# A change to a kernel

A Trainium2 kernel in raw Bass. Each change is traced through the code before it is run; then its result is given, and at the end why.

## The inputs

From the reference program:

~~~python
D_MODEL = 1024
BATCH = 1
SEQ = 256
DEPTH = 2
HEAD_DIM = 64
A_HEADS = 8
B_HEADS = 4
C_HEADS = 4
A_WIDTH = A_HEADS * HEAD_DIM
B_WIDTH = B_HEADS * HEAD_DIM
C_WIDTH = C_HEADS * HEAD_DIM
MIX_WIDTH = A_WIDTH + B_WIDTH + C_WIDTH
MOBA_BLOCK = 256
MOBA_TOPK = 3
MOBA_QCHUNK = 128
RET_CHUNK = 256
MLSTM_CHUNK = 128
PAD_MULT = 256
CONV_K = 4
RMS_EPS = 1e-6
HEAD_NORM_EPS = 1e-5
ROPE_BASE = 10000.0
SPLIT_SIZES = [A_WIDTH] * 4 + [B_WIDTH] * 4 + [C_WIDTH] * 5 + [C_HEADS, C_HEADS]
N_IN = sum(SPLIT_SIZES)
CTX_LEN = 256
GRID_W = 64
NA_HEADS = 6
NA_WIN_H = 8
NA_WIN_W = 16
NA_QBLK_W = 16
NA_KBLK_W = NA_QBLK_W + NA_WIN_W
SW_HEADS = 6
SW_KV_HEADS = 2
SW_WINDOW = 128
SW_BLOCK = 128
CONV_DIM = 256
CONV_WIDTH = 31
D_FF = 2816
EPS = 1e-6
NEG_INF = -1e30
N_BRANCH = 3
N_MOD = 9
A_DIM = NA_HEADS * HEAD_DIM
B_Q_DIM = SW_HEADS * HEAD_DIM
B_KV_DIM = SW_KV_HEADS * HEAD_DIM
IN_DIM = 3 * A_DIM + B_Q_DIM + 2 * B_KV_DIM + 2 * CONV_DIM + N_BRANCH * D_MODEL
def setup_inputs(seed=0):
    out = dict(first_inputs(seed))
    for name, value in second_inputs(seed + 1).items():
        if name != "x":
            out[name + "_2"] = value
    return out
def setup_inputs(seed=0):
    import zlib
    import numpy as np
    out = dict(_drawn_inputs(seed))
    spreads = {}
    factors = {'conv_b': 4.732,
     'ret_norm_w': 5.351,
     'mlstm_norm_w': 6.667,
     'b_gate_2': 8.0,
     'na_rpb_2': 8.0,
     'sw_sink_2': 8.0,
     'conv_dw_b_2': 6.837,
     'conv_ln_g_2': 3.577,
     'conv_ln_b_2': 8.0}
    for name, (base, spread) in spreads.items():
        noise = np.random.default_rng([zlib.crc32(name.encode()), seed]).standard_normal(out[name].shape)
        drawn = base * np.exp(spread * noise) if base else spread * noise
        out[name] = __import__('jax').numpy.asarray(drawn.astype(out[name].dtype))
    for name, factor in factors.items():
        out[name] = (out[name] * factor).astype(out[name].dtype)
    return out
~~~

## The kernel

This version passes the check below. Parts that the changes do not touch are left out, as marked.

~~~python
import concourse.bass as bass
from concourse import mybir
DEPTH = 2
D = 1024
NR = 5
NS = 3
HELD = 3
PARTS = {f: ((0, 8), (8, 6), (14, 8)) if f == 0 else ((0, 6), (6, 8), (14, 8)) for f in (0, 2, 3, 5)}
DENSE_BANKS = (0, 1, 2)
X_, C_ = 0, 1
NORMS = ((0, X_), (1, X_), (3, C_), (2, X_), (3, X_), (4, C_), (4, X_), (5, C_), (5, X_), (6, C_), (6, X_), (7, C_),
         (7, X_), (8, X_), (9, X_))
# ... lines 13 to 23 left out
        self.kind, self.l, self.i, self.bank, self.before, self.c0, self.n = kind, l, i, bank, before, c0, n
        self.halves = range(c0 // 256, (c0 + n + 255) // 256)
        self.cols = slice(c0, c0 + n)
def mix(**steps):
    out = []
    for name, n in steps.items():
        if name == "D":
            n *= 2
        out += [((2 * i + 1) / (2 * n), name) for i in range(n)]
    return [name for _, name in sorted(out, key=lambda x: x[0])]
def plan():
    U, S, T, order = [], [], [], []
    in_bank, ropes, att = {}, {}, {}
    turn = [0]
    def tile(kind, l, i, n, bank=None, c0=0):
        if bank is None:
            bank = DENSE_BANKS[turn[0] % len(DENSE_BANKS)]
            turn[0] += 1
        T.append(Tile(kind, l, i, bank, in_bank.get(bank), c0, n))
        in_bank[bank] = len(T) - 1
        return len(T) - 1
# ... lines 45 to 52 left out
    def feat(w, l, c0, nt, kind, buf, stage, n, i0=0, halves=None):
        us = [(unit((w, l, 0, 8, ((c0 + 128 * i, c0 + 128 * i + 128),)), "f", buf, stage), kind, l, i0 + i) for i in range(nt)]
        if halves:
            passes(us, halves)
        else:
            for u in us:
                passes([u], ((0, n),))
# ... lines 60 to 65 left out
    def pairs(w, l, k0, kt, kind, buf, stage, kb, n, i0=0, nu=4):
        for i in range(i0, i0 + 2 * nu, 2):
            S.append(Step(unit((w, l, k0, kt, ((128 * i, 128 * i + 256),)), "f", buf, stage, kb), 0, n,
                          [tile(kind, l, i, n), tile(kind, l, i + 1, n)]))
# ... lines 70 to 74 left out
    NORM = ["N"] * 10
    for l in range(DEPTH):
        order += ["0"] + (NORM if l else ["S", "S", "N", "H", "H"] + NORM[1:])
        feat("w_in", l, 3072, 4, "cp", "H1", l, 256)
        tokm("w_in", l, ((3584, 3840), (4352, 4360)), (3, 3, 2), "vcg", "H1", l, 2)
        order += mix(D=7, E=2) if l else mix(D=7)
        order += ["Q"] if l else ["K"]
        feat("w_in", l, 2048, 4, "pj", "H1", l, 256, 12)
        tokm("w_in", l, ((3840, 4096), (2560, 2816)), (2, 2, 2, 2), "cobv", "H1", l, 2)
        order += mix(D=8, M=8, E=1)
        feat("w_in", l, 2816, 2, "silu", "H1", l, 256, 16)
        order += mix(D=2, M=2, T=2)
# ... lines 87 to 123 stand in the diff
    order += mix(D=4) + ["1"]
    first = hidden(0, 0, "1", 2, PARTS[0][0][1] - 2)
    ctx(12)
    order += ["D", "D", "N"]
    order += ["D", "D", "N"]
    order += ["D", "N", "N", "D", "N", "N"] * 2
    order += ["D", "D", "N"]
    order += ["D", "D", "N"]
    order += ["D", "N", "D", "N"] + ["D", "N", "D", "N", "N"] * 2
    order += ["D"] * 6
    BORDER = ["("]
    BORDER += ["D", "V", "N", "D", "N", "V"]
    BORDER += ["D", "H", "N", "N", "D", "S", "N", "V"]
    BORDER += ["D", "H", "N", "N", "D", "N", "V"]
    BORDER += ["D", "N", "N", "S", "N", "H", "D", "N"]
    BORDER += ["D", "N", "N", "S", "D", "V", "N", "N"]
    BORDER += ["D", "N", "V", "D", "N", "N"]
    BORDER += ["D", "V", "N", "D"] + [")"] + ["D"] * 4
    def ffn(f, l, name, n, w, before, after):
        halves = BOTH if n == 512 else None
        alone = 2 * PARTS[0][0][1] if f == 0 else 0
        for h, (j0, nj) in enumerate(PARTS[f]):
# ... lines 146 to 159 left out
        out = mix(D=alone, E=5) if alone else []
        nd -= before + after + alone
        return out + (mix(D=nd, E=w) if w else mix(D=nd))
# ... lines 163 to 266 left out
    order = out + ["V"] * (len(S) - n["V"])
# ... lines 268 to 271 left out
    def inc(self, *name):
        self.n += 1
        self.value[name] = self.n
        return self.sem, 1
    def same(self, *name):
        self.value[name] = self.n
    def at(self, *name):
        if not self.sealed:
            return self.sem, 0
        return self.sem, self.value[name]
# ... lines 282 to 284 left out
    def wait_ge(self, sem, value):
        if value > self.had.get(sem.name, 0):
            self.e.wait_ge(sem, value)
            self.had[sem.name] = value
class Counting:
    def then_inc(self, *a):
        return self
# ... lines 292 to 295 left out
def program(nc, t, out):
# ... lines 297 to 301 left out
    U, S, T, order, ROPE, ATT = plan()
# ... lines 303 to 308 left out
    CST = sb("CST", [128, 5 * 128 + 64])
    IDN, TRI, ROT, CAU, CAT = (CST[:, 128 * i:128 * i + 128] for i in range(5))
# ... lines 311 to 315 left out
    MR = sb("MR", [128, 2, 16])
    MOD = sb("MOD", [128, DEPTH, 9, 8, 2])
# ... lines 318 to 320 left out
    def at(name, off, shape, d=f32):
        return nc.alloc_sbuf_tensor_at(name, shape, d, offset=R0 + int(off * K))
# ... lines 323 to 326 left out
    NT = at("NT", 126.5, [128, 2, 512])
    SS = at("SS", 130.5, [128, 512])
    SQ = at("SQ", 132.5, [128, 2, 512])
    DG = at("DG", 136.5, [128, 4, 128])
# ... lines 331 to 334 left out
    AR = at("AR", 114, [128, 2, 1024])
# ... lines 336 to 348 left out
    HN = at("HN", 48.25, [128, 2, 80])
    JK1 = at("JK1", 49, [128, 1024], mybir.dt.bfloat16)
    NT1 = at("NT1", 42.5, [128, 4, 256])
    PJB = at("PJB", 52, [128, 12, 256])
    PJA = at("PJA", 64, [128, 12, 256])
# ... lines 354 to 357 left out
    P1 = at("P1", 99, [128, 2, 384])
# ... lines 359 to 361 left out
    ALI = at("ALI", 103, [128, 384])
    ST1 = at("ST1", 104.5, [128, 256])
# ... lines 364 to 366 left out
    QB = at("QB", 56, [128, 4, 512])
# ... lines 368 to 371 left out
    CV = at("CV", 108.5, [128, 2, 512])
# ... lines 373 to 384 left out
    PS = [nc.alloc_psum_tensor(f"PS{i}", [128, 512], f32) for i in range(8)]
# ... lines 386 to 389 left out
    pd, ad, vd, gd = (signal(f"dense_{e}") for e in ("pe", "act", "dve", "pool"))
    pn, an, vn, gn = (signal(f"norm_{e}") for e in ("pe", "act", "dve", "pool"))
    pm, am, vm, gm = (signal(f"mlstm_{e}") for e in ("pe", "act", "dve", "pool"))
    pr, ar, vr, gr = (signal(f"ret_{e}") for e in ("pe", "act", "dve", "pool"))
    pa, aa, va = (signal(f"att1_{e}") for e in ("pe", "act", "dve"))
# ... lines 395 to 411 left out
    def half(x, h):
        return x[64 * (h % 2):64 * (h % 2) + 64]
    def heads(x, w):
        return x.rearrange("p (h d) -> p h d", d=w)
    def slot(f, j):
        return j - max(j0 for j0, _ in PARTS[f] if j0 <= j)
    SHIFT = {3: 0, 4: 3, 5: 6, 6: 0, 7: 3, 8: 6}
    IF = MA[:, 0:16].rearrange("p (a b) -> p a b", b=8)
    F_, I_ = IF[:, :, 4:8], IF[:, :, 0:4]
    m8 = lambda i: MA[:, 16 + 8 * i:24 + 8 * i].rearrange("p (a b) -> p a b", b=4)
    LS, T1, T2, BB, RR, UU, NU_, WI, EM, DN = (m8(i) for i in range(10))
    BL, MS, WS, MX, RHO = (m8(10 + i)[:, 0, :] for i in range(5))
    NUM = NU1[:, 0:260].rearrange("p (h d) -> p h d", d=65)
    SC0, KT, STT = MI, MK[:, 0:256], MK
    def norm_bank(j, s):
        return 3 if (j, s) == (3, C_) else 7 if j == 2 else 6 + s
    LAST1 = max(u for u in range(NU) if U[u].buf == "H1")
    def pj(i):
        return PJA[:, i, :] if i < 12 else PJB[:, i - 12, :]
    ROWS1 = (slice(0, 128), slice(128, 384))
    def jobs2(l):
        return [(p, x) for p in range(3) for x in range(2 if l == DEPTH - 1 else 4)]
    def keys2(x):
        return (2, 2) if x >= 2 else (0, 4)
    def tensor_program(e):
        q = Waits(e)
        def mm(o, l, r, start=True, stop=True):
            return e.matmul(o, l, r, start=start, stop=stop)
        def released(d):
            if d is None:
                return
            kind = T[d].kind
            if kind == "att":
                q.wait_ge(*va.at("yt", T[d].l, T[d].i))
                return
            if kind == "rope":
                q.wait_ge(*vp.at("rt", T[d].l, T[d].i))
                return
            if kind in ("vcg", "cp", "cobv", "pj", "va", "qa", "v2", "qb", "ua", "ub", "gt0", "gt1", "gt2"):
                q.wait_ge(*ad.at("ev", d))
            if kind not in ("cp", "cobv", "pj", "va", "qa", "v2", "qb", "ua", "ub", "gt0", "gt1", "gt2"):
                q.wait_ge(*vd.at("ev", d))
        def operand(un, k, halves):
            l, kk = un.stage, un.kb + k
            if un.buf == "H1":
# ... lines 457 to 466 left out
            if un.buf == "Y1":
                if kk < 4:
                    q.wait_ge(*va.at("y", l, kk))
                elif kk < 6:
                    q.wait_ge(*vr.at("y", l, kk - 4))
# ... lines 472 to 521 left out
        def norm():
            for j, s in NORMS:
                P = PS[norm_bank(j, s)]
                q.wait_ge(*vk.at("one"))
                if (j, s) == (3, C_):
                    q.wait_ge(*vm.at("yt", 1, 1))
# ... lines 528 to 540 left out
                mm(P[:, 0:256], ONE[:, :], DG[:, 2 * s:2 * s + 2, :]).then_inc(*pn.inc("r", j, s))
                for _ in range(9):
                    yield
        def mlstm():
            P = PS[3]
            for l in range(DEPTH):
# ... lines 547 to 550 left out
                mm(P[:, 8:12], ONE[:, :], MA[:, 16:20]).then_inc(*pm.inc("g", l))
                yield
                for c in range(2):
# ... lines 554 to 558 left out
                    mm(P[:, :], ONE[:, :], MI[:, 0, :]).then_inc(*pm.inc("bc", l, c))
# ... lines 560 to 613 left out
                for i in range(2):
                    q.wait_ge(*vm.at("hn", l))
                    if i:
                        q.wait_ge(*vm.at("yt", l, 0))
                    for x in range(2):
                        c = 256 * x + 128 * i
                        y = e.transpose(P[:, 128 * x:128 * x + 128], HC[:, c:c + 128], IDN)
                    y.then_inc(*pm.inc("y", l, i))
                    yield
        def retention():
            PO = PS[7]
            for l in range(DEPTH):
                for i in range(4):
                    P = PS[4 + i % 2]
                    q.wait_ge(*ad.at("pj", l, 12 + i))
                    if i >= 2:
                        q.wait_ge(*vr.at("rt", l, i - 2))
                    mm(P[:, 0:256], ROT, PJB[:, i, :]).then_inc(*pr.inc("ro", l, i))
                    yield
                for h in range(5):
                    if h < 4:
                        P = PS[4 + h % 2]
                        q.wait_ge(*vr.at("ro", l, 3))
                        if h >= 2:
                            q.wait_ge(*vr.at("sc", l, h - 2))
                        kk, qq = half(PJB, h)[:, 2 + h // 2, :], half(PJB, h)[:, h // 2, :]
                        mm(P[:, 0:256], kk[:, 0:128], qq[:, 0:256])
                        mm(P[:, 256:384], kk[:, 128:256], qq[:, 128:256]).then_inc(*pr.inc("sc", l, h))
                    if h > 0:
                        g = h - 1
                        q.wait_ge(*vr.at("sc", l, g))
# ... lines 645 to 647 left out
                        S = PR[:, g % 2, :]
                        mm(PO[:, 64 * g:64 * g + 64], S[:, 0:128], vv(0))
                        mm(PO[:, 256 + 64 * g:320 + 64 * g], S[:, 128:256], vv(0), True, False)
                        mm(PO[:, 256 + 64 * g:320 + 64 * g], S[:, 256:384], vv(1), False, True).then_inc(
                            *pr.inc("pw", l, g))
                    yield
                for _ in range(6):
                    yield
                for i in range(2):
                    P = PS[4 + i]
                    q.wait_ge(*vr.at("hn", l))
                    for x in range(2):
                        c = 256 * x + 128 * i
                        y = e.transpose(P[:, 128 * x:128 * x + 128], YT[:, c:c + 128], IDN)
                    y.then_inc(*pr.inc("y", l, i))
                    yield
# ... lines 664 to 669 stand in the diff
                        released(d.before)
                        P = PS[d.bank]
                        for y in range(2):
                            q.wait_ge(*ad.at("va", l, y))
                            for a in range(2):
                                q.wait_ge(*aa.at("pt", l, j, a))
                                c = 128 * j + 64 * a
# ... lines 677 to 694 stand in the diff
                            q.wait_ge(*va.at("n", l, j, a))
                            if j:
                                q.wait_ge(*aa.at("pt", l, j - 1, a))
                            for y in range(3):
                                z = e.transpose(PS[5 + a][:, 128 * y:128 * y + 128], P1[:, a, 128 * y:128 * y + 128], IDN)
                            z.then_inc(*pa.inc("t", l, j, a))
                    yield
        def attention2():
            for l in range(DEPTH):
                jobs = jobs2(l)
                n = len(jobs)
                for br in range(2):
                    for i in range(n + 2):
                        if i < n:
                            p, x = jobs[i]
                            if i or br:
                                q.wait_ge(*ab.at("exp", l, *((br, i - 1, 1) if i else (0, n - 1, 1))))
                            else:
                                q.wait_ge(*vn.at("h", 4 + 3 * l, 7, 0))
# ... lines 714 to 722 left out
                            for a in range(2):
                                z = mm(PS[4 + a][:, 0:128 * kt], half(Q_, a)[:, 128 * x:128 * x + 128],
                                       half(K_, a)[:, 128 * k0:128 * (k0 + kt)])
                            z.then_inc(*pb.inc("s", l, br, i))
                        j = i - 1
                        if 0 <= j < n:
                            for a in range(2):
# ... lines 730 to 732 left out
                                for y in range(keys2(jobs[j][1])[1]):
                                    z = e.transpose(PS[6 + a][:, 128 * y:128 * y + 128],
                                                    P2[:, 2 * (j % 2) + a, 128 * y:128 * y + 128], IDN)
                                z.then_inc(*pb.inc("t", l, br, j, a))
                        j = i - 2
                        if 0 <= j < n and jobs[j][1] % 2:
# ... lines 739 to 744 left out
                            for y in range(kt):
                                q.wait_ge(*ad.at("v2", l, k0 + y))
                                for a in range(2):
                                    q.wait_ge(*ab.at("pt", l, br, j, a))
                                    c = 128 * p + 64 * a if br == 0 else 384 + 64 * a
                                    z = mm(PS[3][64 * a:64 * a + 64, 0:256], V2[:, k0 + y, c:c + 64], PT2[:, a, y, :], y == 0,
# ... lines 751 to 753 left out
        def rope():
            for l in range(DEPTH):
                nt = 2 if l == DEPTH - 1 else 4
                for i in range(4):
# ... lines 758 to 760 left out
                    mm(PS[x.bank][:, 0:256], ROT, QB[:, i, 0:256]).then_inc(*pp.inc("ro", l, i))
                    yield
        def lnorm():
            for l in range(DEPTH):
                nt = 2 if l == DEPTH - 1 else 4
                for x in range(nt):
                    P = PS[4]
                    q.wait_ge(*ab.at("exp", l, 1, 3 * nt - 1, 1))
# ... lines 769 to 785 left out
        return dict(D=dense(), N=norm(), M=mlstm(), T=retention(), A=attention1(), B=attention2(), P=rope(), L=lnorm())
    def scalar_program(e):
        q = Waits(e)
        def af(o, i, f, scale=1.0, bias=0.0, acc=None):
            if acc is None:
                return e.activation(o, i, f, bias=bias, scale=scale)
            return e.activation(o, i, f, bias=bias, scale=scale, accum_out=acc)
# ... lines 793 to 810 left out
        def evictions():
            silu = [0]
            for e_ in S:
                un = U[e_.u]
                for d in e_.tiles if un.last else ():
# ... lines 816 to 821 left out
                    elif x.kind == "vcg":
                        q.wait_ge(*pd.at("t", d))
                        af(VC[:, i, :, 0:64], heads(P[:, 0:256], 64), ACT.Copy).then_inc(*ad.inc("ev", d))
# ... lines 825 to 830 left out
                    elif x.kind == "pj":
                        q.wait_ge(*pd.at("t", d))
                        af(pj(i), P[:, 0:n], ACT.Copy, scale=0.125 if i < 4 else 1.0).then_inc(*ad.inc("ev", d))
                        ad.same("pj", l, i)
                    elif x.kind == "silu":
# ... lines 836 to 838 left out
                        if s >= 2:
                            q.wait_ge(*vd.at("silu", s - 2))
# ... lines 841 to 877 left out
                    elif x.kind in ("gt0", "gt1", "gt2"):
# ... lines 879 to 883 left out
                        af(MG[:, i % 4, 0:n], P[:, 0:n], ACT.Tanh, scale=0.5,
                           bias=ST2[:, 216 + 8 * br + i:217 + 8 * br + i]).then_inc(*ad.inc("ev", d))
                        ad.same("gt", l, br, i)
                    elif x.kind == "ob2":
                        q.wait_ge(*gd.at("acc", l, 2, i))
# ... lines 889 to 901 left out
        def norm():
            for j, s in NORMS:
# ... lines 904 to 916 left out
                for k in range(8):
# ... lines 918 to 926 left out
                    else:
                        q.wait_ge(*vw.at("mod", (j - 3) // 3, SHIFT[j]))
                        af(H[:, k, c], NT[:, k % 2, c], ACT.Identity,
                           bias=MOD[:, (j - 3) // 3, SHIFT[j], k, s:s + 1]).then_inc(*an.inc("h", j, k, s))
                    yield
        def mlstm():
            for l in range(DEPTH):
# ... lines 934 to 938 left out
                af(T2, T1, ACT.Exp, scale=-1.0).then_inc(*am.inc("g2", l))
                q.wait_ge(*am.at("g2", l))
                q.wait_ge(*vk.at("one"))
                af(T1, T2, ACT.Ln, bias=ONE[:, 0:1]).then_inc(*am.inc("g3", l))
                yield
                yield
                for c in range(2):
# ... lines 946 to 951 left out
                    for h in range(4):
                        i = af(MI[:, 1, 128 * h:128 * h + 128], MJ[:, 0, 128 * h:128 * h + 128], ACT.Exp,
                               bias=NU_[:, c, h:h + 1])
                    i.then_inc(*am.inc("w", l, c))
                    q.wait_ge(*vm.at("mt", l, c))
                    af(EM[:, c, :], DN[:, c, :], ACT.Exp, scale=-1.0).then_inc(*am.inc("em", l, c))
                    if c:
                        q.wait_ge(*vm.at("wi0", l))
                        af(WI[:, c, :], WI[:, c, :], ACT.Exp).then_inc(*am.inc("wi", l))
# ... lines 961 to 963 left out
                    af(MI[:, 0, :], PS[3][:, :], ACT.Copy).then_inc(*am.inc("pt", l, c))
                    yield
                    yield
                    if c == 0:
                        q.wait_ge(*vm.at("ws0", l))
                        af(WS, WS, ACT.Exp).then_inc(*am.inc("ws", l))
# ... lines 970 to 976 left out
                for i in range(2):
                    q.wait_ge(*vm.at("yt", l, i))
                    af(YH1[:, 6 + i, :], TM1[:, i, 256:512], ACT.Copy).then_inc(*am.inc("yh", l, i))
                    yield
        def retention():
            for l in range(DEPTH):
                for _ in range(15):
                    yield
                for i in range(2):
                    q.wait_ge(*vr.at("yt", l, i))
                    af(YH1[:, 4 + i, :], RT[:, :], ACT.Copy).then_inc(*ar.inc("yh", l, i))
                    yield
# ... lines 989 to 994 stand in the diff
                        af(YH1[:, j, :], RT[:, :], ACT.Copy).then_inc(*aa.inc("yh", l, j))
                    j = i - 1
                    if 0 <= j < 4:
                        for a in range(2):
                            q.wait_ge(*pa.at("t", l, j, a))
# ... lines 1000 to 1014 stand in the diff
                jobs = jobs2(l)
                n = len(jobs)
                for br in range(2):
                    for i in range(n + 2):
                        j = i - 1
                        if 0 <= j < n:
                            x = jobs[j][1]
                            kt = keys2(x)[1]
                            c = slice(128 * (x % 2), 128 * (x % 2) + 128)
                            for a in range(2):
                                q.wait_ge(*pb.at("t", l, br, j, a))
                                if x % 2 == 0 and (j or br):
                                    q.wait_ge(*pb.at("v", l, *((br, j - 1) if j else (0, n - 1))))
                                af(PT2[:, a, 0:kt, c], heads(PS[6 + a][:, 0:128 * kt], 128), ACT.Copy).then_inc(
                                    *ab.inc("pt", l, br, j, a))
                        if i < n:
                            p, x = jobs[i]
                            nk = 128 * keys2(x)[1]
                            for a in range(2):
# ... lines 1034 to 1037 left out
                                af(P2[:, 2 * (i % 2) + a, 0:nk], PS[4 + a][:, 0:nk], ACT.Exp, bias=ST2[:, g:g + 1],
                                   acc=ST2[:, 64 + g:65 + g]).then_inc(*ab.inc("exp", l, br, i, a))
                                if br:
                                    y = 192 + 2 * i + a
                                    af(ST2[:, y:y + 1], vec("sink", 6 * l + p + 3 * a), ACT.Exp, bias=ST2[:, g:g + 1]).then_inc(
                                        *ab.inc("sink", l, i, a))
                        j = i - 2
                        if 0 <= j < n and jobs[j][1] % 2:
# ... lines 1046 to 1048 left out
                            af(YH2[:, 3 * br + p, c], PS[3][:, 0:256], ACT.Copy).then_inc(*ab.inc("yh", l, br, j))
                        yield
        def lnorm():
            for l in range(DEPTH):
                nt = 2 if l == DEPTH - 1 else 4
                for x in range(nt):
                    yield
                    yield
                    for i in range(2):
                        V = LT[:, 1, 256 + 128 * i:384 + 128 * i]
# ... lines 1059 to 1071 left out
    def vector_program(e):
# ... lines 1073 to 1079 left out
        def stt(o, a, s, b, op0, op1, acc=None):
            if acc is None:
                return e.scalar_tensor_tensor(out=o, in0=a, scalar=s, in1=b, op0=op0, op1=op1)
            return e.scalar_tensor_tensor(out=o, in0=a, scalar=s, in1=b, op0=op0, op1=op1, accum_out=acc)
        def rmax(o, i, neg):
            return e.tensor_reduce(o, i, AX.X, ALU.max, negate=neg)
# ... lines 1086 to 1098 left out
        def evictions():
            silu = [0]
            for e_ in S:
                un = U[e_.u]
                for d in e_.tiles if un.last else ():
# ... lines 1104 to 1112 left out
                    elif x.kind == "silu":
# ... lines 1114 to 1116 left out
                        stt(pj(i), TM1[:, s % 2, 0:n], 1.0, P[:, 0:n], ALU.add, ALU.mult).then_inc(*vd.inc("ev", d))
# ... lines 1118 to 1127 left out
                    elif x.kind == "ga":
                        f, F = un.stage - 3, FT[:, i % 2, x.cols]
                        q.wait_ge(*ad.at("ga", d))
                        stt(F, F, 1.0, P[:, 0:n], ALU.add, ALU.mult).then_inc(*vd.inc("ev", d))
                        for s in x.halves:
                            vd.same("ga", f, i, s)
                    elif x.kind == "gb":
# ... lines 1135 to 1138 left out
                        stt(F, F, 0.5, P[:, 0:n], ALU.mult, ALU.mult).then_inc(*vd.inc("ev", d))
# ... lines 1140 to 1159 left out
                    elif x.kind == "ub":
                        V = UT[:, 2, 0:n]
# ... lines 1162 to 1168 left out
                    elif x.kind == "ob0":
                        q.wait_ge(*pd.at("t", d))
                        q.wait_ge(*ad.at("gt", l, 0, i))
                        stt(ACC[:, i, 0:n], MG[:, i % 4, 0:n], 1.0, P[:, 0:n], ALU.add, ALU.mult).then_inc(*vd.inc("ev", d))
                        vd.same("ob", l, 0, i)
                    elif x.kind in ("ob1", "ob2"):
# ... lines 1175 to 1177 left out
                        if br == 2 or i >= 2:
                            q.wait_ge(*gd.at("acc", l, *((br, i - 2) if i >= 2 else (1, 6 + i))))
                        stt(MT[:, i % 2, 0:n], MG[:, i % 4, 0:n], 1.0, P[:, 0:n], ALU.add, ALU.mult).then_inc(
                            *vd.inc("ev", d))
                        vd.same("ob", l, br, i)
                if un.last and T[e_.tiles[0]].kind == "ob2":
                    for d in e_.tiles:
                        l, i, n = T[d].l, T[d].i, T[d].n
                        q.wait_ge(*ad.at("mh", l, i))
                        stt(ML[:, i, 0:n], ACC[:, i, 0:n], 0.5, MH[:, i, 0:n].bitcast(f32), ALU.mult, ALU.subtract).then_inc(
                            *vd.inc("m", l, i))
                yield
        def norm():
            for j, s in NORMS:
# ... lines 1192 to 1225 left out
                for k in range(8):
# ... lines 1227 to 1233 left out
                    stt(N_[:, k % nb, c], X[:, k, c], g, P[:, 0:256], ALU.mult, ALU.mult).then_inc(*vn.inc("t", j, k, s))
# ... lines 1235 to 1239 left out
        def head_norm(x, sig, l, src, dst, ready):
            S, A, V, R = HN[:, x, 0:48], HN[:, x, 48:64], HN[:, x, 64:72], HN[:, x, 72:80]
# ... lines 1242 to 1262 left out
        def mlstm():
            P = PS[3]
            for l in range(DEPTH):
                for i in range(4):
                    A = PJB[:, 8 + i, :]
# ... lines 1268 to 1273 left out
                    ts(A, CP[:, i, 0:256], SM[:, 36 + i:37 + i], SM[:, 52 + i:53 + i], ALU.mult, ALU.add).then_inc(
                        *vm.inc("c", l, i, 0))
                    for j in range(1, 4):
                        q.wait_ge(*vm.at("c", l, i, j - 1))
                        stt(A, CP[:, i, j:j + 256], SM[:, 36 + 4 * j + i:37 + 4 * j + i], A, ALU.mult, ALU.add).then_inc(
                            *vm.inc("c", l, i, j))
                    q.wait_ge(*am.at("t", l, i))
                    stt(A, CP[:, i, 3:259], 1.0, A, ALU.add, ALU.mult).then_inc(*vm.inc("q", l, i))
# ... lines 1282 to 1284 left out
                stt(T1, F_, -1.0, F_, ALU.mult, ALU.max).then_inc(*vm.inc("g1", l))
                q.wait_ge(*am.at("g3", l))
                stt(LS, F_, 0.0, T1, ALU.min, ALU.subtract).then_inc(*vm.inc("g4", l))
# ... lines 1288 to 1294 left out
                for c in range(2):
# ... lines 1296 to 1310 left out
                    rmax(MX, heads(M1, 128), False).then_inc(*vm.inc("mx", l, c))
                    yield
                    if c == 0:
                        rmax(RHO, heads(P[:, :], 128), False).then_inc(*vm.inc("rho0", l))
# ... lines 1315 to 1365 left out
                    stt(DN[:, c, :], NUM[:, :, 64], -1.0, NUM[:, :, 64], ALU.mult, ALU.max).then_inc(*vm.inc("dn0", l, c))
# ... lines 1367 to 1379 left out
                for i in range(2):
                    V = TM1[:, i, 256:512]
                    q.wait_ge(*pm.at("y", l, i))
                    q.wait_ge(*vd.at("pj", l, 18 + i))
                    q.wait_ge(*vm.at("nw", l))
                    stt(V, PJB[:, 6 + i, :], SM[:, 34 + i:35 + i], P[:, 0:256], ALU.mult, ALU.mult).then_inc(*vm.inc("yt", l, i))
# ... lines 1386 to 1388 left out
        def retention():
            PO = PS[7]
            for l in range(DEPTH):
                q.wait_ge(d_one, 48)
                ts(SM[:, 32:34], vec("ret_norm_w", 2 * l, 2), 0.5, None, ALU.mult, None).then_inc(*vr.inc("nw", l))
                for i in range(4):
                    P, A = PS[4 + i % 2], PJB[:, i, :]
                    q.wait_ge(*pr.at("ro", l, i))
                    if i:
                        q.wait_ge(*vr.at("ro", l, i - 1))
                    tt(RT[:, :], P[:, 0:256], CS1[:, 1, :], ALU.mult).then_inc(*vr.inc("rt", l, i))
                    tt(A, A, CS1[:, 0, :], ALU.mult).then_inc(*vr.inc("rc", l, i))
                    q.wait_ge(*vr.at("rc", l, i))
                    tt(A, A, RT[:, :], ALU.add).then_inc(*vr.inc("ro", l, i))
                    yield
                for h in range(5):
                    if h < 4:
# ... lines 1406 to 1408 left out
                        tt(PR[:, h % 2, :], PS[4 + h % 2][:, 0:384], DT[:, h, :], ALU.mult).then_inc(*vr.inc("sc", l, h))
                    yield
                yield from head_norm(0, vr, l, lambda g: PO[:, 64 * g:64 * g + 64], lambda g: YT[:, 64 * g:64 * g + 64],
                                     pr.at("pw", l, 3))
                yield
                for i in range(2):
                    q.wait_ge(*pr.at("y", l, i))
                    q.wait_ge(*vd.at("pj", l, 16 + i))
                    q.wait_ge(*vr.at("nw", l))
                    if i:
                        q.wait_ge(*vr.at("y", l, 0))
                    stt(RT[:, :], PJB[:, 4 + i, :], SM[:, 32 + i:33 + i], PS[4 + i][:, 0:256], ALU.mult, ALU.mult).then_inc(
                        *vr.inc("yt", l, i))
                    q.wait_ge(*ar.at("yh", l, i))
                    tt(YL1[:, 4 + i, :], RT[:, :], YH1[:, 4 + i, :].bitcast(f32), ALU.subtract).then_inc(*vr.inc("y", l, i))
                    yield
# ... lines 1425 to 1430 stand in the diff
                        q.wait_ge(*aa.at("exp", l, j, 1, 1))
                        e.reciprocal(Y, Z).then_inc(*va.inc("r", l, j))
                        q.wait_ge(*va.at("r", l, j))
                        for a in range(2):
                            for x in range(2):
                                P = P1[:, a, ROWS1[x]]
                                z = ts(P, P, Y[:, 2 * a + x:2 * a + x + 1], None, ALU.mult, None)
                            z.then_inc(*va.inc("n", l, j, a))
                    o = i - 2
                    if o >= 0:
                        q.wait_ge(*pa.at("v", l, o))
                        q.wait_ge(*vd.at("pj", l, 8 + o))
                        if o:
                            q.wait_ge(*va.at("y", l, o - 1))
                        else:
# ... lines 1446 to 1461 stand in the diff
                    yield
        def attention2():
            for l in range(DEPTH):
                jobs = jobs2(l)
                n = len(jobs)
                for br in range(2):
                    for i in range(n + 2):
                        j = i - 1
                        if 0 <= j < n:
                            g = 2 * (n * br + j)
                            Z, Y = ST2[:, 64 + g:66 + g], ST2[:, 128 + g:130 + g]
# ... lines 1473 to 1476 left out
                            else:
                                q.wait_ge(*ab.at("exp", l, br, j, 1))
# ... lines 1479 to 1484 left out
                        if i < n:
# ... lines 1486 to 1488 left out
                            for a in range(2):
                                P = PS[4 + a]
# ... lines 1491 to 1496 left out
                            for a in range(2):
                                P, g = PS[4 + a], 2 * (n * br + i) + a
                                M = ST2[:, g:g + 1]
                                if x < 2:
                                    q.wait_ge(*vb.at("b", l, br, i, a))
                                rmax(M, P[:, 0:nk], True).then_inc(*vb.inc("m" if br == 0 else "m0", l, br, i, a))
                            for a in range(2 if br else 0):
                                g, h = 2 * (n * br + i) + a, p + 3 * a
                                M = ST2[:, g:g + 1]
                                q.wait_ge(*vb.at("m0", l, br, i, a))
                                ts(M, M, SM[:, 56 + h:57 + h], None, ALU.min, None).then_inc(*vb.inc("m", l, br, i, a))
# ... lines 1508 to 1515 left out
        def rope():
            for l in range(DEPTH):
                q.wait_ge(d_cs2, 16)
                for i in range(4):
                    A, V = QB[:, i, 0:256], RT2[:, :]
# ... lines 1521 to 1523 left out
                    tt(V, PS[ROPE[l, i].bank][:, 0:256], CS2[:, 1, :], ALU.mult).then_inc(*vp.inc("rt", l, i))
                    tt(A, A, CS2[:, 0, :], ALU.mult).then_inc(*vp.inc("rc", l, i))
                    q.wait_ge(*vp.at("rc", l, i))
                    tt(A, A, V, ALU.add).then_inc(*vp.inc("ro", l, i))
                    yield
        def conv():
            for l in range(DEPTH):
                n = 256 if l == DEPTH - 1 else 512
                for j in range(31):
                    for i in range(2):
                        A = CV[:, i, 0:n].rearrange("p (s n) -> p s n", n=256)
                        x = HP[:, i, 0:n // 256, j:j + 256]
                        w = vec("dw_w", 62 * l + 2 * j + i)
                        if j == 0:
                            q.wait_ge(*vd.at("hp", l, i))
                            ts(A, x, w, vec("dw_b", 2 * l + i), ALU.mult, ALU.add).then_inc(*vc.inc("c", l, j, i))
                        else:
                            q.wait_ge(*vc.at("c", l, j - 1, i))
                            stt(A, x, w, A, ALU.mult, ALU.add).then_inc(*vc.inc("c", l, j, i))
                    yield
        def lnorm():
            S6, MV = ST2[:, 240:246], ST2[:, 246:248]
            for l in range(DEPTH):
                nt = 2 if l == DEPTH - 1 else 4
                for x in range(nt):
# ... lines 1549 to 1572 left out
                    for i in range(2):
# ... lines 1574 to 1576 left out
                        stt(V, V, 1.0, u, ALU.add, ALU.mult).then_inc(*vl.inc("v", l, x, i))
                        q.wait_ge(*al.at("yh", l, x, i))
                        stt(YL2[:, 6 + i, c], V, 0.5, YH2[:, 6 + i, c].bitcast(f32), ALU.mult, ALU.subtract).then_inc(
                            *vl.inc("y", l, x, i))
                    yield
        def ada():
            for l in range(DEPTH):
                q.wait_ge(*aw.at("cb", l))
                stt(CB[:, :, :], AR[:, :, :], 1.0, CB[:, :, :], ALU.add, ALU.mult).then_inc(*vw.inc("cb", l))
                yield
                for i in range(9):
                    both = l == 0 or i < 5
                    M = MR[:, i % 2, :]
                    for k in range(8):
# ... lines 1591 to 1596 left out
                        A = AR[:, y % 2, :]
# ... lines 1598 to 1601 left out
                        stt(A, A, 0.5, CB[:, 0, :], ALU.mult, ALU.mult, M[:, 2 * k:2 * k + 1]).then_inc(*vw.inc("w", l, x))
# ... lines 1603 to 1875 left out
~~~

## The check

Each version is built for the chip and then run in the instruction-level simulator with its race detector on. The run must end, and the outputs must be finite and agree with the reference within bounds. A version can fail by a data race, a semaphore race, a deadlock, NaN or inf, wrong values, a read of memory that it has not written, or a refusal by the build. The simulator fills memory that was never written with NaN and refuses most reads of bytes that still belong to an earlier tile.

## Change 1, to the kernel above

~~~diff
--- before.py
+++ after.py
@@ -87,37 +87,36 @@
         feat("w_in", l, 0, 8, "pj", "H1", l, 256, 0)
         tokm("w_in", l, ((1024, 1536),), (2, 2, 2, 2), "va", "H1", l, 2)
         order += mix(D=12, M=14, T=15, E=7 if l else 6)
-        def heads(i, n):
-            for j in range(i, i + n):
-                if j >= 2:
-                    att[l, j - 2] = T[tile("att", l, j - 2, 256)]
-            return ["A"] * n
-        feat("w_in", l, 1536, 2, "silu", "H1", l, 256, 8)
-        order += mix(D=2, M=2) + heads(0, 1)
-        feat("w_in", l, 1792, 2, "silu", "H1", l, 256, 10)
-        order += mix(D=2, M=2) + heads(1, 1)
-        feat("w_in", l, 4096, 2, "silu", "H1", l, 256, 18)
-        order += mix(D=2, M=2) + ["M", "M"] + heads(2, 1)
+        def heads(i):
+            att[l, i - 2] = T[tile("att", l, i - 2, 256)]
+            return ["A"]
+        for i, c in enumerate((1536, 1664, 1792, 1920, 4096, 4224)):
+            feat("w_in", l, c, 1, "silu", "H1", l, 256, 8 + i if i < 4 else 14 + i)
+            order += mix(D=1, M=1) + ["A"] * (2, 0, 1, 1, 1, 0)[i]
+        order += ["M", "M"] + heads(2)
         if l == 0:
             pairs("w_out", l, 4, 4, "o1", "Y1", l, 4, 256, 0, 2)
-            order += mix(D=1) + heads(3, 1) + mix(D=1)
-            order += heads(4, 1)
-            pairs("w_out", l, 4, 4, "o1", "Y1", l, 4, 256, 4, 2)
-            order += mix(D=2, E=1) + heads(5, 1)
+            order += mix(D=1) + ["A"] + mix(D=1) + heads(3)
+            pairs("w_out", l, 4, 4, "o1", "Y1", l, 4, 256, 4, 1)
+            order += mix(D=1) + ["A"] + heads(4)
+            pairs("w_out", l, 4, 4, "o1", "Y1", l, 4, 256, 6, 1)
+            order += mix(D=1, E=1) + ["A"] + heads(5)
             pairs("w_out", l, 0, 4, "o0", "Y1", l, 0, 256)
             order += mix(D=4, E=2)
     def ctx(n):
         passes([first.pop(0) for _ in range(n)], BOTH[:1])
     order += ["N"]
     pairs("w_out", 1, 4, 4, "o1", "Y1", 1, 4, 256, 0, 1)
-    order += ["D", "D", "N"]
+    order += ["D", "D", "N", "A"]
     pairs("w_out", 1, 4, 4, "o1", "Y1", 1, 4, 256, 2, 1)
-    order += ["D", "N", "N", "D", "N", "N"] + heads(3, 1)
-    pairs("w_out", 1, 4, 4, "o1", "Y1", 1, 4, 256, 4, 2)
-    order += ["D", "N", "N", "D", "N", "N", "D", "D"] + heads(4, 1)
+    order += ["D", "N", "N", "D", "N", "N"] + heads(3)
+    pairs("w_out", 1, 4, 4, "o1", "Y1", 1, 4, 256, 4, 1)
+    order += ["D", "N", "N", "D", "N", "N", "A"] + heads(4)
+    pairs("w_out", 1, 4, 4, "o1", "Y1", 1, 4, 256, 6, 1)
+    order += ["D", "D"]
     first = hidden(0, 0, "1", 0, 2)
     ctx(2)
-    order += ["D"] * 4 + heads(5, 1)
+    order += ["D"] * 4 + ["A"] + heads(5)
     ctx(2)
     order += ["D"] * 4
     pairs("w_out", 1, 0, 4, "o0", "Y1", 1, 0, 256)
@@ -664,6 +663,19 @@
         def attention1():
             for l in range(DEPTH):
                 for i in range(6):
+                    if i < 4:
+                        if i:
+                            q.wait_ge(*aa.at("exp", l, i - 1, 1, 1))
+                        else:
+                            q.wait_ge(*vr.at("yt", l, 1))
+                        q.wait_ge(*ad.at("pj", l, i))
+                        q.wait_ge(*ad.at("pj", l, 4 + i))
+                        for x in range(2):
+                            for a in range(2):
+                                z = mm(PS[4 + 3 * a][:, ROWS1[x]], half(PJA, a)[:, i, 128 * x:128 * x + 128],
+                                       half(PJA, a)[:, 4 + i, 0:128 * (x + 1)])
+                        z.then_inc(*pa.inc("s", l, i))
+                    yield
                     j = i - 2
                     if j >= 0:
                         d = ATT[l, j]
@@ -677,18 +689,6 @@
                                 z = mm(P[64 * a:64 * a + 64, 128 * y:256], VA[:, y, c:c + 64],
                                        PT1[:, a, 0:256] if y == 0 else PT1[:, a, 256:384], y == 0, y == 1)
                         z.then_inc(*pa.inc("v", l, j))
-                    if i < 4:
-                        if i:
-                            q.wait_ge(*aa.at("exp", l, i - 1, 1, 1))
-                        else:
-                            q.wait_ge(*vr.at("yt", l, 1))
-                        q.wait_ge(*ad.at("pj", l, i))
-                        q.wait_ge(*ad.at("pj", l, 4 + i))
-                        for x in range(2):
-                            for a in range(2):
-                                z = mm(PS[4 + 3 * a][:, ROWS1[x]], half(PJA, a)[:, i, 128 * x:128 * x + 128],
-                                       half(PJA, a)[:, 4 + i, 0:128 * (x + 1)])
-                        z.then_inc(*pa.inc("s", l, i))
                     j = i - 1
                     if 0 <= j < 4:
                         for a in range(2):
@@ -989,6 +989,16 @@
         def attention1():
             for l in range(DEPTH):
                 for i in range(6):
+                    if i < 4:
+                        for a in range(2):
+                            for x in range(2):
+                                g = 4 * i + 2 * a + x
+                                q.wait_ge(*va.at("m", l, i, a, 1))
+                                if i:
+                                    q.wait_ge(*pa.at("t", l, i - 1, a))
+                                af(P1[:, a, ROWS1[x]], PS[4 + 3 * a][:, ROWS1[x]], ACT.Exp, bias=ST1[:, g:g + 1],
+                                   acc=ST1[:, 64 + g:65 + g]).then_inc(*aa.inc("exp", l, i, a, x))
+                    yield
                     j = i - 2
                     if j >= 0:
                         q.wait_ge(*va.at("yt", l, j))
@@ -1000,15 +1010,6 @@
                             if j:
                                 q.wait_ge(*pa.at("v", l, j - 1))
                             af(PT1[:, a, :], PS[5 + a][:, 0:384], ACT.Copy).then_inc(*aa.inc("pt", l, j, a))
-                    if i < 4:
-                        for a in range(2):
-                            for x in range(2):
-                                g = 4 * i + 2 * a + x
-                                q.wait_ge(*va.at("m", l, i, a, 1))
-                                if i:
-                                    q.wait_ge(*pa.at("t", l, i - 1, a))
-                                af(P1[:, a, ROWS1[x]], PS[4 + 3 * a][:, ROWS1[x]], ACT.Exp, bias=ST1[:, g:g + 1],
-                                   acc=ST1[:, 64 + g:65 + g]).then_inc(*aa.inc("exp", l, i, a, x))
                     yield
         def attention2():
             for l in range(DEPTH):
@@ -1425,6 +1426,17 @@
         def attention1():
             for l in range(DEPTH):
                 for i in range(6):
+                    if i < 4:
+                        q.wait_ge(*pa.at("s", l, i))
+                        for a in range(2):
+                            P = PS[4 + 3 * a][:, 0:384]
+                            stt(P, ALI[:, :], 2.0 ** -(2 * i + a + 1), P, ALU.mult, ALU.add).then_inc(*va.inc("b", l, i, a))
+                        for a in range(2):
+                            q.wait_ge(*va.at("b", l, i, a))
+                            for x in range(2):
+                                g = 4 * i + 2 * a + x
+                                rmax(ST1[:, g:g + 1], PS[4 + 3 * a][:, ROWS1[x]], True).then_inc(*va.inc("m", l, i, a, x))
+                    yield
                     j = i - 1
                     if 0 <= j < 4:
                         Z, Y = ST1[:, 64 + 4 * j:68 + 4 * j], ST1[:, 128 + 4 * j:132 + 4 * j]
@@ -1446,16 +1458,6 @@
                             q.wait_ge(*vr.at("y", l, 1))
                         stt(RT[:, :], PJA[:, 8 + o, :], 0.5, PS[ATT[l, o].bank][:, 0:256], ALU.mult, ALU.mult).then_inc(
                             *va.inc("yt", l, o))
-                    if i < 4:
-                        q.wait_ge(*pa.at("s", l, i))
-                        for a in range(2):
-                            P = PS[4 + 3 * a][:, 0:384]
-                            stt(P, ALI[:, :], 2.0 ** -(2 * i + a + 1), P, ALU.mult, ALU.add).then_inc(*va.inc("b", l, i, a))
-                        for a in range(2):
-                            q.wait_ge(*va.at("b", l, i, a))
-                            for x in range(2):
-                                g = 4 * i + 2 * a + x
-                                rmax(ST1[:, g:g + 1], PS[4 + 3 * a][:, ROWS1[x]], True).then_inc(*va.inc("m", l, i, a, x))
                     if o >= 0:
                         q.wait_ge(*aa.at("yh", l, o))
                         tt(YL1[:, o, :], RT[:, :], YH1[:, o, :].bitcast(f32), ALU.subtract).then_inc(*va.inc("y", l, o))
~~~

### Trace

1. The diff by hunk.
 - `plan()`, layer part: `heads` now returns one "A". Six one-unit `feat` calls replace three two-unit calls, with "A" counts (2, 0, 1, 1, 1, 0). The `o1` pairs for i0=4 split into i0=4 and i0=6. Banks 0–2 and the `before` chain are touched.
 - `plan()`, border part: the same split for layer 1, with "N" tokens between the "A" tokens.
 - Tensor `attention1`: the score matmuls (`PS[4]`, `PS[7]`, `pa "s"`) move to the front, followed by a new `yield`.
 - Scalar `attention1`: the exp block (`P1`, `ST1`, `aa "exp"`) moves to the front, followed by a `yield`.
 - Vector `attention1`: bias and maximum (`va "b"`, `va "m"`) move to the front, followed by a `yield`.

2. Token counts. Each generator now yields 12 times per layer. The loop gives 2+0+1+1+1+0 = 5 and `heads(2)` gives 1. Layer 0 then adds A, heads(3), A, heads(4), A, heads(5), which makes 12, and layer 1 adds the same six. Writing Aia and Aib for the halves of trip i, `heads(2)` falls on A2b, where `j = i - 2` first reads `ATT[l, 0]`. Tiles and halves therefore line up.

3. Other counts. M was 2+2+2+2 = 8 and is now 6+2 = 8. In this stretch `mix` doubles D: formerly 3 × 4 = 12, now 6 × 2 = 12. N in the border is 1+1+4+4 = 10 in both. `pairs(..., 256, 4, 1)` covers `range(4, 6, 2)`, and the next call covers `range(6, 8, 2)`, so all eight `o1` tiles remain.

4. Does the bank chain close? In layer 0, take att0 in bank b. The four `o1` tiles take b+1, b+2, b, b+1. Att1 takes b+2 after the second of them, the same predecessor as before. Two more tiles take b and b+1, so att2 takes b+2 with att1 as `before`. `released` then waits on `va.at("yt", l, 1)`, which the Vector engine raises in A3b from `pa "v"` of the Tensor A3b, both earlier than A4b. Att3 follows att2 in the same way. The chain is sound.

5. Hazards on the score banks. `PS[4]` and `PS[7]` for trip i are written after `q.wait_ge(*aa.at("exp", l, i - 1, 1, 1))`. The Scalar queue is strict FIFO, and this wait covers its last read; that exp itself waited on `va "m"`, so the Vector reads are also past. Trip 0 keeps `vr.at("yt", l, 1)`. No race appears here.

6. Hazards on `P1`. It has one slot per a, so exp(i) must not overwrite what the transposes of i-1 read. The moved Scalar block keeps `if i: q.wait_ge(*pa.at("t", l, i - 1, a))`. The data are safe, but where is that increment issued? `z.then_inc(*pa.inc("t", l, j, a))` stands in the block `j = i - 1`, after the new `yield`. It is therefore issued in Tensor Aib, while the wait is in Scalar Aia.

7. The chain for i=1. Scalar in A1a stops on `pa "t"` of (l, 0, 0). Tensor issues it in A1b after `q.wait_ge(*va.at("n", l, j, a))`. Vector raises `va "n"` of j=0 also in A1b, past its new `yield`. So Scalar cannot leave A1a until Tensor and Vector have both worked through every token between A1a and A1b. If any of those tokens needs Scalar work queued after A1a, the three engines form a cycle.
 In the old code the exp of trip i, the normalisation and the transposes of i-1 were all in one token with nothing between. The old Scalar block also waited on `pa "t"` for `pt` first, so the same wait was harmless.

8. What stands between the halves, beside whatever tokens the omitted lines insert at each step? i=0: nothing, because A0a and A0b are adjacent and exp(0) has no `pa "t"` wait. i=1: the step for column 1920, with one M. i=2: the step for 4224 with one M, then `["M", "M"]`, then A2b. i=3 in layer 0: an `o1` step. i=3 in layer 1: `["D", "N", "N", "D", "N", "N"]`. i=4 and 5 have no exp.

9. Do the M tokens of i=2 need Scalar? These are the last three of the layer's M tokens, at the tail of `mlstm`. The Scalar tail waits on `vm.at("yt", l, i)` and copies into `YH1[:, 6 + i, :]`, incrementing `am "yh"`. The Vector tail writes `V` under `vm "yt"`; its next three lines are left out. The printed retention twin follows the same step with `q.wait_ge(*ar.at("yh", l, i))` and a subtract of `YH1`. If the omitted lines do likewise, Vector stops in an M before A2b on a copy queued behind Scalar's A2a.

10. Do the evictions need Scalar? One eviction trip exists per step, and the steps in this stretch are `silu`. Vector runs `stt(pj(i), TM1[:, s % 2, 0:n], 1.0, P[:, 0:n], ALU.add, ALU.mult)`. Scalar runs its own `silu` branch, which waits on `vd "silu"` of `s - 2`, the shape of a two-slot `TM1` that Scalar fills. At roughly one V per step, a V falls between A1a and A1b. Its Vector part would need a Scalar result queued after the blocked exp(1). Exact V placement is left out.

11. Does layer 1 add another case? This is the norm (3, C). Scalar reads `NT[:, k % 2, c]` for j ≥ 3 and writes `H`, while Vector fills `N_[:, k % nb, c]`. Four N tokens lie between A3a and A3b. Two slots cannot hold four trips without Scalar freeing them, and Scalar would still be in exp(3) waiting for `pa "t"` of 2. The guard lines are omitted, so this is a third probable cycle.

12. Could queue depth or reordering release it? The Trainium skill's PSUM page calls the Scalar and Vector queues strict FIFO, and its Tensor page limits reordering to weight loads. A later Scalar copy cannot overtake a waiting exp. Nothing printed changes the halves' token positions for one engine alone.

13. Weighing. Counts, banks, operands and data guards hold; no new operand or name appears. The fault is in progress: Scalar's first half waits on work in the other engines' second half, across M, V and N tokens that exchange results with Scalar. The first such gap is A1a–A1b in layer 0, then A2a–A2b. Since the deciding Vector waits are partly unseen, some doubt remains. The forecast is a deadlock in the first layer's attention.

Verdict before the run: it deadlocks (chance of passing: 13 in 100).

### Result

The version deadlocked.

~~~text
DeadlockException: Deadlock detected!
simulate(): machine quiescent with 34 timeline(s) still parked — deadlock:
  core 0 I-10539: parked on SemWait { wait: SyncWait { sync_type: semaphore, id: 118, ant_name: Some("s_att1_dve"), wait_mode: sem_ge_imm, wait_value: Some(14), wait_reg: None }, receive_overhead_ns: 29 }
  core 0 I-1336: parked on SemWait { wait: SyncWait { sync_type: semaphore, id: 116, ant_name: Some("s_att1_pe"), wait_mode: sem_ge_imm, wait_value: Some(3), wait_reg: None }, receive_overhead_ns: 8 }
  core 0 I-192: parked on SemWait { wait: SyncWait { sync_type: semaphore, id: 102, ant_name: Some("s_dense_dve"), wait_mode: sem_ge_imm, wait_value: Some(44), wait_reg: None }, receive_overhead_ns: 0 }
[cut]
~~~

## Trying a fix

Steps 6 to 8 found it. Recounted, `s_att1_pe` 3 is `pa "t"` (0, 0, 0), awaited by Scalar's exp(1) in A1a; `s_att1_dve` 14 is `va "n"` (0, 0, 0), awaited by Tensor in A1b. Vector's own wait is cut. The moved exp block needs its `yield` first.

~~~diff
--- before.py
+++ after.py
@@ -990,4 +990,5 @@
             for l in range(DEPTH):
                 for i in range(6):
+                    yield
                     if i < 4:
                         for a in range(2):
@@ -999,5 +1000,4 @@
                                 af(P1[:, a, ROWS1[x]], PS[4 + 3 * a][:, ROWS1[x]], ACT.Exp, bias=ST1[:, g:g + 1],
                                    acc=ST1[:, 64 + g:65 + g]).then_inc(*aa.inc("exp", l, i, a, x))
-                    yield
                     j = i - 2
                     if j >= 0:
~~~

Scalar's first half becomes empty, so work between the halves no longer sits behind exp(i). Its `pa "t"` wait meets transposes of the same second half, fed by `va "n"` there. Scores and maxima stay early; the next scores wait on exp from an earlier token. Twelve yields per layer remain, and `P1` keeps its guard. The risk left is a second cycle in the dense bank chain or the border's left-out waits; it seems small. Chance of passing: 86 in 100.

The patched version passed the check.

The pass bears out that Scalar's wait in exp(1), placed ahead of the work between the halves, closed the cycle; it was not run on a chip. The patched version cures the fault without a new wait. It gives up the Scalar part of the change: every exp, trip 0's too, is back in the second half, so no exp starts ahead of the work between the halves. That a `silu` eviction held Vector stays a guess at left-out lines.

## Why change 1 failed

The deciding rule is in the code: each engine runs its tokens in order, so a wait in one engine's first half may rest on another engine's second half only if nothing that must run before the awaited increment needs work that the waiting engine has queued after the wait. Before the change, exp of a trip, the normalisation and the transposes of the trip before stood in one token, with nothing between them.

A chip, not run, would hang too: the waits are real and the Trainium skill calls the Scalar and Vector queues strict FIFO.

The trace in hindsight. Step 7 decided it, and steps 6 and 8 hold with it: the run stopped in the gap between A1a and A1b in layer 0. Step 10 rested on left-out `silu` waits and on a guessed V placement; the message as shown does not print Vector's wait.

Steps 9 and 11 named further cycles, also on left-out lines. The failing run never reached them. The patched version lacks that dependence, since exp(2) and exp(3) now stand in A2b and A3b, behind those M and N tokens. The counts in steps 2 to 4 recompute correctly.

To carry over. When a `yield` splits a pipelined trip across engines, check for every wait in the first half whether its increment now lies in another engine's second half; if so, work placed between the halves must not need what the waiting engine has queued after that wait, or the waiting block must move to the second half, or the buffer needs a second slot, with the wait set back to the trip that last used the slot.
